# A change to a kernel

A Trainium2 kernel in Tile for eight cores. Each change is traced through the code before it is run; then its result is given, and at the end why.

## The inputs

From the reference program:

~~~python
D_MODEL = 1024
BATCH = 1
SEQ = 256
DEPTH = 1
NSA_HEADS = 8
NSA_KV_GROUPS = 2
NSA_HPG = NSA_HEADS // NSA_KV_GROUPS
NSA_HEAD_DIM = 64
NSA_WIDTH = NSA_HEADS * NSA_HEAD_DIM
NSA_KV_WIDTH = NSA_KV_GROUPS * NSA_HEAD_DIM
CMP_BLK = 32
CMP_STRIDE = 16
CMP_HID = 256
SEL_BLK = 64
N_SEL = 16
WINDOW = 512
Q_BLK = 128
ROPE_THETA = 10000.0
GDN_HEADS = 4
GDN_HEAD_DIM = 128
GDN_WIDTH = GDN_HEADS * GDN_HEAD_DIM
CONV_K = 4
GDN_CHUNK = 64
MIX_WIDTH = NSA_WIDTH + GDN_WIDTH
IN_SPLITS = (NSA_WIDTH, 6 * NSA_KV_WIDTH, 3 * NSA_HEADS, 3 * GDN_WIDTH, GDN_WIDTH, GDN_HEADS, GDN_HEADS)
IN_COLS = NSA_WIDTH + 6 * NSA_KV_WIDTH + 3 * NSA_HEADS + 4 * GDN_WIDTH + 2 * GDN_HEADS
PEER_HEADS = 8
PEER_TOPK = 16
N_KEYS = 128
N_EXPERTS = N_KEYS * N_KEYS
PEER_DKEY = 256
PEER_TBLK = 128
NEG_INF = -1e30
FORCE = 1e4
kernel_name = 'hybrid_nsa_gdn_peer'
_drawn_inputs = setup_float32
def setup_float32(seed: int = 0) -> dict:
    key = jax.random.key(0)
    ks = jax.random.split(key, 20)
    f32 = jnp.float32
    nrm = lambda k, shape, s: jax.random.normal(k, shape, f32) * s
    dt = jnp.exp(jax.random.uniform(ks[10], (DEPTH, GDN_HEADS), f32, math.log(1e-3), math.log(1e-1)))
    return {
        'x': nrm(ks[0], (BATCH, SEQ, D_MODEL), 1.0),
        'attn_norm': 1.0 + nrm(ks[1], (DEPTH, D_MODEL), 0.02),
        'w_in': nrm(ks[2], (DEPTH, D_MODEL, IN_COLS), D_MODEL ** -0.5),
        'nsa_q_gain': 1.0 + nrm(ks[3], (DEPTH, NSA_HEAD_DIM), 0.02),
        'nsa_k_gain': 1.0 + nrm(ks[4], (DEPTH, 3, NSA_HEAD_DIM), 0.02),
        'cmp_pos': nrm(ks[5], (DEPTH, 2, CMP_BLK, NSA_HEAD_DIM), 0.1),
        'cmp_w1': nrm(ks[6], (DEPTH, 2, CMP_BLK * NSA_HEAD_DIM, CMP_HID), (CMP_BLK * NSA_HEAD_DIM) ** -0.5),
        'cmp_w2': nrm(ks[7], (DEPTH, 2, CMP_HID, NSA_HEAD_DIM), CMP_HID ** -0.5),
        'gdn_conv': nrm(ks[8], (DEPTH, CONV_K, 3 * GDN_WIDTH), CONV_K ** -0.5),
        'gdn_a_log': jnp.log(jax.random.uniform(ks[9], (DEPTH, GDN_HEADS), f32, 1.0, 16.0)),
        'gdn_dt_bias': dt + jnp.log(-jnp.expm1(-dt)),
        'gdn_out_gain': 1.0 + nrm(ks[11], (DEPTH, GDN_HEAD_DIM), 0.02),
        'w_out': nrm(ks[12], (DEPTH, MIX_WIDTH, D_MODEL), MIX_WIDTH ** -0.5),
        'ffn_norm': 1.0 + nrm(ks[13], (DEPTH, D_MODEL), 0.02),
        'peer_w_query': nrm(ks[14], (DEPTH, D_MODEL, PEER_HEADS * PEER_DKEY), D_MODEL ** -0.5),
        'peer_subkeys': nrm(ks[15], (DEPTH, 2, N_KEYS, PEER_DKEY // 2), (PEER_DKEY // 2) ** -0.5),
        'peer_u': nrm(ks[16], (DEPTH, N_EXPERTS, D_MODEL), D_MODEL ** -0.5),
        'peer_v': nrm(ks[17], (DEPTH, N_EXPERTS, D_MODEL), 0.5),
    }
def setup_float32(seed=0):
    import zlib
    import numpy as np
    out = dict(_drawn_inputs(seed))
    spreads = {}
    factors = {'nsa_q_gain': 4.114, 'nsa_k_gain': 4.711}
    for name, (base, spread) in spreads.items():
        noise = np.random.default_rng([zlib.crc32(name.encode()), seed]).standard_normal(out[name].shape)
        drawn = base * np.exp(spread * noise) if base else spread * noise
        out[name] = jnp.asarray(drawn.astype(out[name].dtype))
    for name, factor in factors.items():
        out[name] = (out[name] * factor).astype(out[name].dtype)
    return out
def setup_inputs():
    return {k: jnp.asarray(v).astype(jnp.bfloat16) for k, v in setup_float32(0).items()}
~~~

## The kernel

This version passes the check below. Parts that the changes do not touch are left out, as marked.

~~~python
import contextlib
import math
import ml_dtypes
import numpy as np
import concourse.bass as bass
from concourse import mybir
F32 = mybir.dt.float32
BF = mybir.dt.bfloat16
F32R = mybir.dt.float32r
U16 = mybir.dt.uint16
ACT = mybir.ActivationFunctionType
ALU = mybir.AluOpType
# ... lines 13 to 22 left out
def _constants():
# ... lines 24 to 46 left out
    for tt in range(2):
        b["mc%d" % tt] = np.where((n[None] * 16 + 31 <= tt * 128 + p[:, None]) & (n[None] < 15), 0.0, NEG)
    b["bd16"] = (i // 16 == j // 16).astype(np.float32)
    for s in (32, 64, 128):
        b["lv%d" % s] = ((i // s == j // s) & (i // (s // 2) < j // (s // 2))).astype(np.float32)
    b["iota"] = np.broadcast_to(i, (128, 128)).astype(np.float32)
    def pack(d, dt):
        off, parts, at = {}, [], 0
        for k, v in d.items():
            off[k] = (at, at + v.shape[1])
            at += v.shape[1]
            parts.append(v.astype(np.float32))
# ... lines 59 to 64 stand in the diff
    out = outs[0]
    (foff, farr), (aoff, aarr), (boff, barr) = _constants()
    fdram, adram = nc.inline_tensor(farr, name="constf"), nc.inline_tensor(aarr, name="consta")
    bdram = nc.inline_tensor(barr, name="constb")
    mm = PE.matmul
    with tc.sbuf_pool(name="sb", bufs=1) as sb, tc.psum_pool(name="ps", bufs=1) as psp:
        tags = {"g8": 7, "ut": 4, "x0": 3, "x1": 3, "z0": 2, "z1": 2, "n15": 4, "oh": 2, "gx": 2, "ac": 2, "cf": 2, "pt": 2, "sh1": 1, "sh2": 2, "sh3": 1, "jx": 1}
# ... lines 72 to 76 left out
        def T(shape, dt, name, tag=None):
            pool = sb if name in keep or tag in ("g8", "ut") else phase[-1]
            if tag is None:
                return pool.tile(shape, dt, name=name)
            if tag == "t1":
                return pool.tile(shape, dt, name=name, bufs=2)
            return pool.tile(shape, dt, name=name, tag="tag_" + tag, bufs=tags[tag])
        def PS(tag, dt=F32):
            return psp.tile([128, 512 if dt == F32 else 1024], dt, name="b" + tag, tag=tag, bufs=banks[tag])
        def bc(col, n):
            return col.to_broadcast([128, n])
        def bmid(m, a):
            return m.rearrange("p (x b) -> p x b", x=1).to_broadcast([m.shape[0], a, m.shape[1]])
# ... lines 90 to 97 left out
        for tt in range(2):
            SY.dma_start(out=xt[:, tt, :], in_=xsrc[:, tt, :])
        ca = T(list(aarr.shape), BF, "ca")
        SC.dma_start(out=ca[:], in_=adram[:])
        gn = T([8, 2, 128], BF, "gn")
        SC.dma_start(out=gn[:, 0, :], in_=ins["attn_norm"][0].rearrange("(k p) -> k p", p=128))
# ... lines 104 to 106 left out
        def wl(dst, at, n):
            SY.dma_start(out=dst, in_=w_in[:, :, bass.ds(at, n)])
# ... lines 109 to 151 left out
        A = {k: ca[:, a:e] for k, (a, e) in aoff.items()}
        B = {k: cb[:, a:e] for k, (a, e) in boff.items()}
        Fc = {k: cf[:, a:e] for k, (a, e) in foff.items()}
        idb, onesb, idf = A["ident"], A["ones"], Fc["ident"]
# ... lines 156 to 165 left out
        def load_uv(lst, src, name, q):
            t = T([128, 4, 1024], BF, "%s%d" % (name, q), "g8")
            lst.append(t)
# ... lines 169 to 186 left out
        def more_v(e, q):
            if q == len(vload):
                vload.append(load_uv(v_nat, vsrc, "v", q))
# ... lines 190 to 193 left out
        GP.memset(eps[:], 1e-6)
        onec = T([128, 1], F32, "onec")
        GP.memset(onec[:], 1.0)
        mhalf = T([128, 2], F32, "mhalf")
        GP.memset(mhalf[:], -0.5)
        yy = T([128, 2, 128], BF, "yy")
        GP.memset(yy[:], 0.0)
        xc = T([128, 3, 260], F32R, "xc", "sh3")
        zf = T([128, 4], F32, "zf")
        GP.memset(zf[:], 0.0)
        for m in range(3):
            GP.tensor_copy(xc[:, m, 0:4], zf[:])
# ... lines 206 to 208 left out
        def weave(*gens):
            live = [[next(g), i, g] for i, g in enumerate(gens)]
            while live:
                live.sort(key=lambda e: e[:2])
                e = live[0]
                try:
                    e[0] = max(e[0], next(e[2]))
                except StopIteration:
                    live.pop(0)
# ... lines 218 to 231 left out
        def heat(count):
            pw = PS("n")
            for _ in range(2 * count):
                mm(pw[:, 0:256], lhsT=warm[:, 0:128], rhs=warm[:], start=True, stop=True)
        heat(5)
        for tt in range(2):
# ... lines 238 to 244 left out
            DVE.tensor_scalar(ss[:, tt : tt + 1], ss[:, tt : tt + 1], 1.0 / 1024, 1e-6, ALU.mult, ALU.add)
            GP.tensor_tensor(r[:, tt : tt + 1], ss[:, tt : tt + 1], mhalf[:, tt : tt + 1], ALU.pow)
        for k in range(4):
            SC.activation(xgh[:, k, :], xp(k), ACT.Copy, scale=ga32[:, k : k + 1])
            DVE.tensor_scalar(xgh[:, k + 4, :], xp(k + 4), ga32[:, k + 4 : k + 5], None, ALU.mult)
        for tt in range(2):
            DVE.tensor_scalar(dgh[:, tt, :], idb, r[:, tt : tt + 1], None, ALU.mult)
            DVE.scalar_tensor_tensor(dgl[:, tt, :], idb, r[:, tt : tt + 1], dgh[:, tt, :], ALU.mult, ALU.subtract)
        heat(2)
# ... lines 254 to 258 left out
        dgw = T([128, 12, 128], F32R, "dgw", "sh1")
        kq = T([128, 2, 256], BF, "kq")
        vT = T([128, 256], BF, "vT")
        def widen(m):
            (GP if m else DVE).tensor_tensor(dgw[:, m * 4 : m * 4 + 4, :], bmid(idb, 4), bin_(cw[:, m * 4 : m * 4 + 4], 128), ALU.mult)
        def conv4(m):
            p = PS("n" if m == 2 else "a")
            for j in range(4):
# ... lines 267 to 274 stand in the diff
        for m in range(3):
            PE.transpose(p[:, 4 * m : 4 * m + 4], cwn[:, m, :], idb[0:4, 0:4])
        DVE.tensor_copy(cols[:, 8:20], p[:, 0:12])
        for m in range(3):
            widen(m)
        pr = PS("g")
        for s, dg in enumerate((dgh, dgl)):
            mm(pr[:, 0:256], lhsT=onesb, rhs=dg[:].rearrange("p a b -> p (a b)"), start=s == 0, stop=s == 1)
        SC.activation(rbc[:], pr[:, 0:256], ACT.Copy)
# ... lines 284 to 294 left out
        yy_, last = {}, {}
# ... lines 296 to 299 left out
        ogf = T([128, 2], F32, "ogf")
        onr = T([128, 128], F32R, "onr")
        GP.tensor_copy(onr[:], onesb)
# ... lines 303 to 382 stand in the diff
                c_ = slice(c * 128, c * 128 + 128)
                pd = PS("a")
# ... lines 385 to 524 stand in the diff
            for k in range(8):
                PE.transpose(p3[:, k, :], u_nat[i // 4][:, i % 4, k * 128 : k * 128 + 128], idb)
            return i, p3
        def u_keep(turn, eng):
            i, p3 = turn
            o = uT[i // 4][:, :, (i % 4) * 128 : (i % 4) * 128 + 128]
            if eng is SC:
                SC.activation(o, p3, ACT.Copy)
# ... lines 533 to 557 left out
        def hidden(ph, jj, h, half):
            j_ = slice(jj * 64, jj * 64 + 64)
            for i in range(half * 16, half * 16 + 16):
                rhs = xin[j_, 0 : 2 - jj, half].rearrange("p s (n i) -> p i s n", i=16)[:, i % 16]
                out_ = ph[:, h * 32 : h * 32 + 32 - 16 * jj].rearrange("p (s n) -> p s n", n=16)
                mm(out_, lhsT=w1[half][j_, i % 16, h * 128 : h * 128 + 128], rhs=rhs, start=i == 0, stop=i == 31)
        def gelu(ph, jj):
            j_ = slice(2 * jj, 2 * jj + 2)
# ... lines 566 to 796 stand in the diff
        rep = T([128, 128, 16], BF, "rep")
        GP.tensor_copy(rep[:], bin_(B["iota"], 16))
        mixA = T([128, 8, 256], BF, "mixA")
        with tc.collective(replica_groups=GROUPS, shared_outs=[mixA[:]], sems=1) as cc:
            inc = cc.remote_dma_broadcast_einops(mixA[:], mixT[:], remote_sem=cc.sems[0], repeat="R p t -> S p R t")
# ... lines 802 to 816 left out
        io16 = B["iota"][:, 0:16]
# ... lines 818 to 830 left out
        def scores():
            yield 61.8
            px = [PS("a"), PS("a")]
            for tt in range(2):
# ... lines 835 to 838 left out
                SC.activation(pay[tt][:, 0:128], o, ACT.Copy, scale=gfs)
                DVE.scalar_tensor_tensor(pay[tt][:, 128:256], o, gfs, pay[tt][:, 0:128], ALU.mult, ALU.subtract)
# ... lines 841 to 847 left out
            with tc.collective(replica_groups=GROUPS, shared_outs=[x2A[0][:], x2A[1][:], sA[:]], sems=3) as cc:
                pat = "R p f -> S p R f"
# ... lines 850 to 864 left out
            SC.activation(resid[:].rearrange("p a b -> p (a b)"), p[:, 0:256], ACT.Copy)
# ... lines 866 to 872 left out
            def match(tt):
# ... lines 874 to 876 left out
                SC.activation(sS[tt][:].rearrange("p a b -> p (a b)"), p[:, 0:256], ACT.Copy)
# ... lines 878 to 882 left out
            SC.activation(qrs[0][:].rearrange("p a b -> p (a b)"), pqr[0][:, 0:256], ACT.Copy)
# ... lines 884 to 887 left out
            SC.activation(qrs[1][:].rearrange("p a b -> p (a b)"), pqr[1][:, 0:256], ACT.Copy)
            yield 71.9
            match(1)
        def norm():
            yield 67.0
            DVE.tensor_reduce(r2[:], sA[:].rearrange("p r t -> p t r"), AX.X, ALU.add)
            DVE.tensor_scalar(r2[:], r2[:], 1.0 / 1024, 1e-6, ALU.mult, ALU.add)
            GP.tensor_tensor(r2[:], r2[:], mhalf[:], ALU.pow)
            for q in range(1, 4):
                vload.append(load_uv(v_nat, vsrc, "v", q))
                for h in range(2):
                    GP.tensor_copy(v_nat[q][0:1, 2 * h, 0:1], r2[0:1, 0:1])
                    vload[q](SY, h)
            for tt in range(2):
                DVE.tensor_scalar(dg2[:, tt, :], idf, r2[:, tt : tt + 1], None, ALU.mult)
# ... lines 903 to 906 left out
            SC.activation(r2b[:].rearrange("p a b -> p (a b)"), pr2[:, 0:256], ACT.Copy)
# ... lines 908 to 961 left out
        def slots(tt):
# ... lines 963 to 967 left out
            with tc.collective(replica_groups=GROUPS, shared_outs=[sli[tt][:]], sems=1, stream="t%d" % tt) as cc:
                inc = cc.remote_dma_broadcast_einops(sli[tt][:], slo[:], remote_sem=cc.sems[0], rearrange="R k q (S c) -> S (R k) q c")
# ... lines 970 to 983 left out
        def exchange(tt):
            g = gin[tt]
            with tc.collective(replica_groups=GROUPS, shared_outs=[g[:]], sems=1, stream="t%d" % tt) as cc:
                inc = cc.remote_dma_broadcast_einops(
                    g[:].rearrange("p r i t -> p r (i t)"), gsd[tt][:].rearrange("p s i t -> p s (i t)"),
                    remote_sem=cc.sems[0], rearrange="R p S f -> S p R f")
# ... lines 990 to 1057 left out
        def scatter(tt):
# ... lines 1059 to 1061 left out
            with tc.collective(replica_groups=GROUPS, shared_outs=[prt[tt][:]], sems=1, stream="t%d" % tt) as cc:
                inc = cc.remote_dma_broadcast_einops(prt[tt][:], part[:], remote_sem=cc.sems[0], rearrange="R p S f -> S p R f")
                cc.wait_inc(cc.sems[0], inc, acquire=[prt[tt][:]])
        def total(tt):
# ... lines 1066 to 1069 left out
            with tc.collective(replica_groups=GROUPS, shared_outs=[res[tt][:]], sems=1, stream="t%d" % tt) as cc:
                inc = cc.remote_dma_broadcast_einops(res[tt][:], fin[tt][:], remote_sem=cc.sems[0], repeat="R p f -> S p R f")
# ... lines 1072 to 1089 left out
~~~

## The check

Each version is built for the chip and then run in the instruction-level simulator with its race detector on. The run must end, and the outputs must be finite and agree with the reference within bounds. A version can fail by a data race, a semaphore race, a deadlock, NaN or inf, wrong values, a read of memory that it has not written, or a refusal by the build. The simulator fills memory that was never written with NaN and refuses most reads of bytes that still belong to an earlier tile. Tile gives a tile its slot at its first write; tiles of one tag take their slots in the order in which the code first writes them, while other ready work may be reordered; a deadlock over slots is found when the kernel is built. The race detector takes semaphore waits and drains, with what follows from them, as order. Queue order serves between TensorE's matmuls and transposes, except in the row-tile case below; on another engine it does not order a compute instruction's write after an earlier compute instruction's read, whatever the distance. It also counts as data races, when nothing orders them, two engines on one PSUM bank and 32-partition quadrant, reads included; two matmuls from different row tiles of one tiling mode into one bank and quadrant; and two Pool instructions in which different Q7 cores both read or both write the same 16 partitions, the cores being counted from each operand's start partition. A wait on an engine's compute instruction covers its earlier compute instructions. Most reads of SBUF or PSUM bytes last written under another tensor's name are refused, padding included.

## Change 1, to the kernel above

~~~diff
--- before.py
+++ after.py
@@ -59,6 +59,7 @@
         return off, np.ascontiguousarray(np.concatenate(parts, 1).astype(dt))
     bf = ml_dtypes.bfloat16
     return pack(f, np.float32), pack(a, bf), pack(b, bf)
+PLAN = "llllllllllllllllllllllllllllllllllllllllllllllllllllllllllllllllllllllllllllllllllllllllllvvvvvvvvvvvvvvvvvvvvvvvvvvvvvvvvvvvvvvvvvvvvvvvvvvvvvvvvvvvvvvvvvvvvvvvvvvvvvvvvvvvvvvvvvvggggggggggggggggggggggggggggggggggggggggggggggggggggggggggggggggggggggggggggggggggggggggggssssssssssssssssssssssssssssssssssssssssssssssssssssssssssssssssssssssssssssssssssssssssss000000000000000000000000000000000000000000000000000000000000000000000000000000000000000000111111111111111111111111111111111111111111111111111111111111111111111111111111111111111111tttttttttttttttttttttttttttttttttttttttttttttttttttttttttttttttttttttttttttttttttttttttttteeeeeeeeeeeeeeeeeeeeeeeeeeeeeeeeeeeeeeeeeeeeeeeeeeeeeeeeeeeeeeeeeeeeeeeeeeeeeeeeeeeeeeeeeezzzzzzzzzzzzzzzzzzzzzzzzzzzzzzzzzzzzzzzzzzzzzzzzzzzzzzzzzzzzzzzzzzzzzzzzzzzzzzzzzzzzzzzzzzyyyyyyyyyyyyyyyyyyyyyyyyyyyyyyyyyyyyyyyyyyyyyyyyyyyyyyyyyyyyyyyyyyyyyyyyyyyyyyyyyyyyyyyyyyaaaaaaaaaaaaaaaaaaaaaaaaaaaaaaaaaaaaaaaaaaaaaaaaaaaaaaaaaaaaaaaaaaaaaaaaaaaaaaaaaaaaaaaaaappppppppppppppppppppppppppppppppppppppppppppppppppppppppppppppppppppppppppppppppppppppppppqqqqqqqqqqqqqqqqqqqqqqqqqqqqqqqqqqqqqqqqqqqqqqqqqqqqqqqqqqqqqqqqqqqqqqqqqqqqqqqqqqqqqqqqqqcccccccccccccccccccccccccccccccccccccccccccccccccccccccccccccccccccccccccccccccccccccccccckkkkkkkkkkkkkkkkkkkkkkkkkkkkkkkkkkkkkkkkkkkkkkkkkkkkkkkkkkkkkkkkkkkkkkkkkkkkkkkkkkkkkkkkkkmmmmmmmmmmmmmmmmmmmmmmmmmmmmmmmmmmmmmmmmmmmmmmmmmmmmmmmmmmmmmmmmmmmmmmmmmmmmmmmmmmmmmmmmmmuuuuuuuuuuuuuuuuuuuuuuuuuuuuuuuuuuuuuuuuuuuuuuuuuuuuuuuuuuuuuuuuuuuuuuuuuuuuuuuuuuuuuuuuuunnnnnnnnnnnnnnnnnnnnnnnnnnnnnnnnnnnnnnnnnnnnnnnnnnnnnnnnnnnnnnnnnnnnnnnnnnnnnnnnnnnnnnnnnn"
 def kernel(tc, ins, outs):
     nc = tc.nc
     PE, DVE, SC, GP, SY = nc.tensor, nc.vector, nc.scalar, nc.gpsimd, nc.sync
@@ -267,8 +268,9 @@
                 mm(p[:, 0:256], lhsT=dgw[:, m * 4 + j, :], rhs=xc[:, m, j : j + 256], start=j == 0, stop=j == 3)
             return p
         def lows():
+            yield
             for k in range(8):
-                yield (18.6, 19.0, 19.7, 20.3, 20.6, 23.1, 23.5, 24.3)[k]
+                yield
                 DVE.scalar_tensor_tensor(xgl[:, k, :], xp(k), ga32[:, k : k + 1], xgh[:, k, :], ALU.mult, ALU.subtract)
         chan_proj(0)
         p = PS("g", BF)
@@ -303,80 +305,111 @@
         def quad(ps):
             return ps[:].rearrange("p (a c b) -> p a c b", a=2, c=2)
         def values():
-            yield 20.5
+            yield
             chan.append(PS("n")[:, 0:256])
             chan_proj(2)
-            heat(2)
-            yield 21.5
+            yield
             DVE.tensor_tensor(xc[:, 2, 3:259], chan[2], rbc[:], ALU.mult)
-            yield 24.8
+            yield
             p = conv4(2)
+            yield
             sv = T([128, 384], F32, "sv", "n15")
             xv = T([128, 384], F32, "xv", "n15")
-            yield 25.2
+            yield
             DVE.tensor_scalar(sv[:, 0:256], p[:, 0:256], -85.0, None, ALU.max)
+            yield
             SC.activation(xv[:, 0:256], p[:, 0:256], ACT.Copy)
-            yield 27.0
+            yield
             SC.activation(sv[:, 0:256], sv[:, 0:256], ACT.Exp, scale=-1.0)
-            yield 27.7
+            yield
             SC.activation(sv[:, 0:256], sv[:, 0:256], ACT.Ln, bias=onec[:])
-            yield 28.25
+            yield
             SC.activation(sv[:, 0:256], sv[:, 0:256], ACT.Exp, scale=-1.0)
+            yield
             GP.tensor_tensor(vT[:], sv[:, 0:256], xv[:, 0:256], ALU.mult)
+            yield
+        gd = {}
+        IT = T([128, 2, 128], BF, "IT")
+        sc3 = T([128, 4], F32, "sc3")
+        Tu = [T([128, 128], BF, "Tu%d" % c) for c in range(2)]
         def gdn():
-            yield 18.5
+            yield
+            yield
             sqb = T([128, 2, 256], BF, "sqb")
             iur = T([128, 256], F32R, "iur")
             DVE.tensor_copy(iur[:], cf[:, 0:256])
+            yield
             idr, utr = iur[:, 0:128], iur[:, 128:256]
             ab = T([128, 2, 2], F32, "ab")
             hb32 = T([128, 2], F32, "hb32")
             DVE.tensor_copy(hb32[:], hb[:])
-            yield 19.1
+            yield
             DVE.tensor_tensor(sqb[:, 0], kq[:, 0], kq[:, 0], ALU.mult)
+            yield
             for tt in range(2):
                 DVE.tensor_scalar(tok[:, tt, 192:194], pab[:, tt * 2 : tt * 2 + 2], r[:, tt : tt + 1], None, ALU.mult)
+                yield
             DVE.tensor_scalar(ab[:, 0, :], tok[:, :, 192], hb32[:, 0:1], None, ALU.add)
+            yield
             DVE.tensor_scalar(ab[:, 1, :], tok[:, :, 193], -1.0, None, ALU.mult)
+            yield
             sp = T([128, 2, 2], F32, "sp")
             DVE.scalar_tensor_tensor(sp[:], ab[:], -1.0, ab[:], ALU.mult, ALU.min)
-            yield 19.5
+            yield
             DVE.tensor_tensor(sqb[:, 1], kq[:, 1], kq[:, 1], ALU.mult)
-            heat(1)
+            yield
             pkk = PS("a")
             pk = [pkk[:, 0:256], pkk[:, 256:512]]
             for c in range(2):
                 c_ = slice(c * 128, c * 128 + 128)
                 mm(pk[c].rearrange("p (a b) -> p a b", a=2), lhsT=kq[:, 0, c_], rhs=kq[:, :, c_], start=True, stop=True)
+                yield
             pst = PS("g")
             for a in range(2):
                 for c in range(2):
                     mm(pst[:, a * 2 + c : a * 2 + c + 1], lhsT=sqb[:, a, c * 128 : c * 128 + 128], rhs=onesb[:, 0:1], start=True, stop=True)
-            yield 20.8
+                    yield
+            yield
             ea = T([128, 1], F32, "ea")
             SC.activation(sp[:], sp[:], ACT.Exp)
+            yield
             SC.activation(sp[:], sp[:], ACT.Ln, bias=onec[:])
+            yield
             SC.activation(ea[:], hb32[:, 1:2], ACT.Exp)
+            yield
             lr = T([128, 4], F32, "lr")
             SC.activation(lr[:], pst[:, 0:4], ACT.Ln, bias=eps[:])
+            yield
             DVE.scalar_tensor_tensor(sp[:], ab[:], 0.0, sp[:], ALU.max, ALU.add)
+            yield
             vv = T([128, 4, 2], F32R, "vv")
             DVE.tensor_scalar(vv[:, 0, :], sp[:, 0, :], ea[:], -1.0, ALU.mult, ALU.mult)
+            yield
             lk = T([128, 2], F32, "lk")
             DVE.tensor_scalar(vv[:, 2, :], lr[:, 0:2], 0.5, None, ALU.mult)
+            yield
             DVE.tensor_scalar(lk[:], lr[:, 0:2], -0.5, None, ALU.mult)
+            yield
             DVE.tensor_scalar(vv[:, 3, :], lr[:, 2:4], -0.5, math.log(128**-0.5), ALU.mult, ALU.add)
+            yield
             bL = T([128, 2], F32, "bL")
             DVE.scalar_tensor_tensor(vv[:, 1, :], sp[:, 1, :], -1.0, lk[:], ALU.mult, ALU.add)
+            yield
             DVE.scalar_tensor_tensor(bL[:], sp[:, 1, :], -1.0, lk[:], ALU.mult, ALU.add)
+            yield
             pgc = PS("g")
             mm(pgc[:, 0:2], lhsT=utr, rhs=vv[:, 0, :], start=True, stop=True)
+            yield
             mm(pgc[:, 2:4], lhsT=onr[:], rhs=vv[:, 0, :], start=True, stop=True)
+            yield
             gc = T([128, 4], F32, "gc")
             DVE.tensor_copy(gc[:], pgc[:, 0:4])
+            yield
             bU = T([128, 2], F32, "bU")
             DVE.tensor_tensor(bU[:], lk[:], gc[:, 0:2], ALU.subtract)
+            yield
             DVE.tensor_tensor(bL[:], bL[:], gc[:, 0:2], ALU.add)
+            yield
             Dm = T([128, 2, 3, 128], F32, "Dm")
             eg = T([128, 128], F32, "eg")
             for c in range(2):
@@ -385,140 +418,183 @@
                 nq = 3 + c
                 pd4 = pd[:, 0 : nq * 128].rearrange("p (q n) -> p q n", q=nq)
                 mm(pd4, lhsT=bc(vv[:, 0, c : c + 1], 128), rhs=bmid(utr, nq), start=True, stop=False)
+                yield
                 mm(pd4, lhsT=idb, rhs=cb[:, 0 : nq * 128].rearrange("p (q n) -> p q n", q=nq), start=False, stop=False)
+                yield
                 for q, kind in enumerate((1, 2, 3, 3)[:nq]):
                     mm(pd4[:, q], lhsT=bc(vv[:, kind, c : c + 1], 128), rhs=idr, start=False, stop=q == nq - 1)
+                    yield
                 SC.activation(Dm[:, c, 0, :], pd4[:, 0], ACT.Exp, bias=bU[:, c : c + 1])
+                yield
                 SC.activation(Dm[:, c, 1, :], pd4[:, 1], ACT.Exp, bias=bL[:, c : c + 1], scale=-1.0)
+                yield
                 SC.activation(Dm[:, c, 2, :], pd4[:, 2], ACT.Exp, bias=bU[:, c : c + 1])
+                yield
                 if c:
                     SC.activation(eg[:], pd4[:, 3], ACT.Exp)
-                yield 21.9 + 0.6 * c
-            IT = T([128, 2, 128], BF, "IT")
-            Ad, X, Al = [], [], []
-            for c in range(2):
-                yield 23.8 + 1.0 * c
-                AU = T([128, 2, 128], F32R, "AU%d" % c)
-                DVE.tensor_tensor(AU[:], bmid(pk[c][:, 0:128], 2), Dm[:, c, 0:2, :], ALU.mult)
-                ad = T([128, 2, 128], F32R, "Ad%d" % c)
-                DVE.tensor_tensor(ad[:], AU[:], bmid(B["bd16"], 2), ALU.mult)
-                x = T([128, 2, 2, 128], F32R, "X%d" % c, "x%d" % c)
-                al = {}
-                for s in (32, 64, 128):
-                    al[s] = T([128, 128], F32R, "Al%d_%d" % (s, c))
-                    GP.tensor_tensor(al[s][:], AU[:, 1], B["lv%d" % s], ALU.mult)
-                Ad.append(ad)
-                X.append(x)
-                Al.append(al)
+                    yield
+                yield
+            gd.update(bU=bU, bL=bL, gc=gc, sp=sp, Dm=Dm, pk=pk, eg=eg, sqb=sqb)
+        def inverse(c):
+            yield
+            pk, Dm = gd["pk"], gd["Dm"]
+            AU = T([128, 2, 128], F32R, "AU%d" % c)
+            DVE.tensor_tensor(AU[:], bmid(pk[c][:, 0:128], 2), Dm[:, c, 0:2, :], ALU.mult)
+            yield
+            Ad = T([128, 2, 128], F32R, "Ad%d" % c)
+            DVE.tensor_tensor(Ad[:], AU[:], bmid(B["bd16"], 2), ALU.mult)
+            yield
+            x = T([128, 2, 2, 128], F32R, "X%d" % c, "x%d" % c)
+            al = {}
+            for s in (32, 64, 128):
+                al[s] = T([128, 128], F32R, "Al%d_%d" % (s, c))
+                GP.tensor_tensor(al[s][:], AU[:, 1], B["lv%d" % s], ALU.mult)
+                yield
+            q4 = quad(PS("a"))
+            for a in range(2):
+                mm(q4[:, a, 0], lhsT=Ad[:, 1 - a], rhs=Ad[:, a], start=True, stop=True)
+                yield
+            SC.activation(x[:, :, 0, :], q4[:, :, 0], ACT.Copy)
+            yield
+            DVE.tensor_tensor(x[:, :, 1, :], bmid(idf, 2), Ad[:], ALU.subtract)
+            yield
+            DVE.tensor_tensor(IT[:, c, :], pk[c][:, 128:256], Dm[:, c, 2, :], ALU.mult)
+            yield
+            for lvl in range(3):
                 q4 = quad(PS("a"))
+                y = T([128, 2, 2, 128], F32R, "X%d" % c, "x%d" % c)
                 for a in range(2):
-                    mm(q4[:, a, 0], lhsT=Ad[c][:, 1 - a], rhs=Ad[c][:, a], start=True, stop=True)
-                SC.activation(X[c][:, :, 0, :], q4[:, :, 0], ACT.Copy)
-                DVE.tensor_tensor(x[:, :, 1, :], bmid(idf, 2), ad[:], ALU.subtract)
-                DVE.tensor_tensor(IT[:, c, :], pk[c][:, 128:256], Dm[:, c, 2, :], ALU.mult)
-            for lvl in range(3):
-                for c in range(2):
-                    yield 25.4 + 0.9 * lvl + 0.6 * c
-                    x = X[c]
-                    q4 = quad(PS("a"))
+                    if lvl < 2:
+                        mm(q4[:, a], lhsT=x[:, 1 - a, 0], rhs=x[:, a], start=True, stop=True)
+                        yield
+                    else:
+                        mm(q4[:, a, 1], lhsT=x[:, 1 - a, 0], rhs=x[:, a, 1], start=True, stop=True)
+                        yield
+                if lvl < 2:
+                    SC.activation(y[:, :, 0, :], q4[:, :, 0], ACT.Copy)
+                    yield
+                DVE.tensor_tensor(y[:, :, 1, :], x[:, :, 1, :], q4[:, :, 1], ALU.add)
+                yield
+                x = y
+            R = x[:, :, 1, :]
+            for s in (32, 64, 128):
+                pz = PS("a")
+                Z = T([128, 128], F32R, "Z%d" % c, "z%d" % c)
+                mm(pz[:, 0:128], lhsT=al[s][:], rhs=R[:, 0], start=True, stop=True)
+                yield
+                SC.activation(Z[:], pz[:, 0:128], ACT.Copy)
+                yield
+                pr = quad(PS("a"))
+                mm(pr[:, 0, 0], lhsT=R[:, 1], rhs=Z[:], start=True, stop=True)
+                yield
+                if s < 128:
+                    mm(pr[:, 1, 0], lhsT=Z[:], rhs=R[:, 1], start=True, stop=True)
+                    yield
                     y = T([128, 2, 2, 128], F32R, "X%d" % c, "x%d" % c)
-                    for a in range(2):
-                        if lvl < 2:
-                            mm(q4[:, a], lhsT=x[:, 1 - a, 0], rhs=x[:, a], start=True, stop=True)
-                        else:
-                            mm(q4[:, a, 1], lhsT=x[:, 1 - a, 0], rhs=x[:, a, 1], start=True, stop=True)
-                    if lvl < 2:
-                        SC.activation(y[:, :, 0, :], q4[:, :, 0], ACT.Copy)
-                    DVE.tensor_tensor(y[:, :, 1, :], x[:, :, 1, :], q4[:, :, 1], ALU.add)
-                    X[c] = y
-            sc3 = T([128, 4], F32, "sc3")
+                    DVE.tensor_tensor(y[:, :, 1, :], R, pr[:, :, 0], ALU.subtract)
+                    yield
+                    R = y[:, :, 1, :]
+                else:
+                    DVE.tensor_tensor(Tu[c][:], R[:, 0], pr[:, 0, 0], ALU.subtract)
+                    yield
+        def scales():
+            yield
+            bU, bL, gc, sp, eg = (gd[k] for k in ("bU", "bL", "gc", "sp", "eg"))
             DVE.tensor_tensor(sc3[:, 0:1], gc[:, 2:3], bU[:, 0:1], ALU.add)
+            yield
             DVE.tensor_copy(sc3[:, 1:2], bL[:, 1:2])
+            yield
             DVE.tensor_scalar(sc3[:, 2:4], sp[:, 1, :], -1.0, None, ALU.mult)
+            yield
             SC.activation(sc3[:], sc3[:], ACT.Exp)
-            R = [X[c][:, :, 1, :] for c in range(2)]
-            Tu = [T([128, 128], BF, "Tu%d" % c) for c in range(2)]
-            yy_["sc3"] = sc3
+            yield
             GP.tensor_tensor(qd1[:], kq[:, 1, 128:256], eg[:], ALU.mult)
-            for li, s in enumerate((32, 64, 128)):
-                for c in range(2):
-                    yield 28.0 + 1.1 * li + 0.5 * c
-                    pz = PS("a")
-                    Z = T([128, 128], F32R, "Z%d" % c, "z%d" % c)
-                    mm(pz[:, 0:128], lhsT=Al[c][s][:], rhs=R[c][:, 0], start=True, stop=True)
-                    SC.activation(Z[:], pz[:, 0:128], ACT.Copy)
-                    yield 28.4 + 1.1 * li + 0.5 * c
-                    pr = quad(PS("a"))
-                    mm(pr[:, 0, 0], lhsT=R[c][:, 1], rhs=Z[:], start=True, stop=True)
-                    if s < 128:
-                        mm(pr[:, 1, 0], lhsT=Z[:], rhs=R[c][:, 1], start=True, stop=True)
-                        y = T([128, 2, 2, 128], F32R, "X%d" % c, "x%d" % c)
-                        DVE.tensor_tensor(y[:, :, 1, :], R[c], pr[:, :, 0], ALU.subtract)
-                        R[c] = y[:, :, 1, :]
-                    else:
-                        DVE.tensor_tensor(Tu[c][:], R[c][:, 0], pr[:, 0, 0], ALU.subtract)
+            yield
+        def gdn_end():
+            yield
+            sqb = gd["sqb"]
             vn = T([128, 2, 128], BF, "vn")
             S1 = T([128, 128], BF, "S1")
             w1T = T([128, 128], BF, "w1T")
-            yield 31.5
+            yield
             pv0 = PS("a")
             mm(pv0[:, 0:128], lhsT=Tu[0][:], rhs=vb[:, 0, :], start=True, stop=True)
+            yield
             DVE.tensor_copy(vn[:, 0, :], pv0[:, 0:128])
+            yield
             pw1 = PS("a")
             mm(pw1[:, 0:128], lhsT=kb1[:], rhs=Tu[1][:], start=True, stop=True)
+            yield
             SC.activation(w1T[:], pw1[:, 0:128], ACT.Copy, scale=-1.0)
-            yield 32.2
+            yield
             pw2 = PS("a")
             mm(pw2[:, 0:128], lhsT=kd0[:], rhs=vn[:, 0, :], start=True, stop=True)
+            yield
             DVE.tensor_copy(S1[:], pw2[:, 0:128])
-            yield 32.8
+            yield
             pu1 = PS("a")
             mm(pu1[:, 0:128], lhsT=Tu[1][:], rhs=vb[:, 1, :], start=True, stop=False)
+            yield
             mm(pu1[:, 0:128], lhsT=w1T[:], rhs=S1[:], start=False, stop=True)
+            yield
             DVE.tensor_copy(vn[:, 1, :], pu1[:, 0:128])
-            yield 33.4
+            yield
             po = PS("a")
             po2 = [po[:, 0:128], po[:, 128:256]]
             mm(po2[0][:, 0:128], lhsT=IT[:, 0, :], rhs=vn[:, 0, :], start=True, stop=True)
+            yield
             mm(po2[1][:, 0:128], lhsT=qd1[:], rhs=S1[:], start=True, stop=False)
+            yield
             mm(po2[1][:, 0:128], lhsT=IT[:, 1, :], rhs=vn[:, 1, :], start=False, stop=True)
+            yield
             os_ = T([128, 2], F32, "os_")
             for c in range(2):
                 SC.activation(sqb[:, 0, c * 128 : c * 128 + 128], po2[c], ACT.Square, accum_out=os_[:, c : c + 1])
-            yield 34.2
+                yield
+            yield
             DVE.tensor_scalar(os_[:], os_[:], 1.0 / 128, 1e-6, ALU.mult, ALU.add)
+            yield
             GP.tensor_tensor(os_[:], os_[:], mhalf[:], ALU.pow)
+            yield
             yy_["po2"], yy_["os"] = po2, os_
         kd0 = T([128, 128], BF, "kd0")
         kb1 = T([128, 128], BF, "kb1")
         vb = T([128, 2, 128], BF, "vb")
         qd1 = T([128, 128], BF, "qd1")
         def turned():
-            yield 28.7
-            sc3 = yy_["sc3"]
+            yield
+            yield
             pt = PS("g", BF)
             for c in range(2):
                 c_ = slice(c * 128, c * 128 + 128)
                 PE.transpose(pt[:, c_], kq[:, 0, c_], idb)
+                yield
                 PE.transpose(pt[:, 256 + c * 128 : 384 + c * 128], vT[:, c_], idb)
+                yield
             for at, e, dst, a, s in ((29.05, DVE, vb[:, 0, :], 256, 2), (29.55, SC, kb1[:], 128, 1), (30.15, SC, kd0[:], 0, 0), (30.65, DVE, vb[:, 1, :], 384, 3)):
-                yield at
+                yield
                 if e is SC:
                     SC.activation(dst, pt[:, a : a + 128], ACT.Copy, scale=sc3[:, s : s + 1])
+                    yield
                 else:
                     DVE.tensor_scalar(dst, pt[:, a : a + 128], sc3[:, s : s + 1], None, ALU.mult)
+                    yield
         def gdn_tail():
-            yield 35.8
+            yield
             po2, os_ = yy_["po2"], yy_["os"]
             for c in range(2):
                 DVE.scalar_tensor_tensor(yy[:, c, 64:128], po2[c][:, 0:64], os_[:, c : c + 1], gz[:, c, :], ALU.mult, ALU.mult)
+                yield
             DVE.tensor_copy(ogf[64:128, 0:1], ogb[64:128, :])
+            yield
             DVE.tensor_copy(ogf[:, 1:2], gfb[:])
-            yield 36.4
+            yield
             py = PS("a", BF)
             for c in range(2):
                 PE.transpose(py[:, c * 128 : c * 128 + 128], yy[:, c, :], idb)
+                yield
             SC.activation(mixT[64:128, :], py[64:128, 0:256], ACT.Copy, scale=ogf[64:128, 0:1])
+            yield
         def u_turn(i, tag="u"):
             p = PS(tag, BF)
             p3 = p[:].rearrange("p (k e) -> p k e", k=8)
@@ -566,231 +642,308 @@
             ph3 = ph[:, 0:64].rearrange("p (h n) -> p h n", h=2)
             if jj == 0:
                 SC.activation(hs[:], ph3, ACT.Copy)
+                yield
                 for h in range(2):
                     DVE.scalar_tensor_tensor(hx[:, h, :], hs[:, h, 16:31], hs[:, h, 15:16], hs[:, h, 0:15], ALU.add, ALU.add)
+                    yield
             else:
                 for h in range(2):
                     DVE.tensor_scalar(hx[:, 2 + h, :], ph3[:, h, 0:15], ph3[:, h, 15:16], None, ALU.add)
+                    yield
             DVE.tensor_tensor(h2_[:, j_], hx[:, j_], hx[:, j_], ALU.mult)
+            yield
             DVE.tensor_scalar(h2_[:, j_], h2_[:, j_], 0.044715 * c2, c2, ALU.mult, ALU.add)
+            yield
             DVE.tensor_tensor(h3_[:, j_], h2_[:, j_], hx[:, j_], ALU.mult)
+            yield
             SC.activation(h3_[:, j_], h3_[:, j_], ACT.Exp, scale=-1.0)
+            yield
         def gelu2(jj):
             j_ = slice(2 * jj, 2 * jj + 2)
             DVE.tensor_scalar(h3_[:, j_], h3_[:, j_], 1.0, None, ALU.add)
+            yield
             DVE.reciprocal(h3_[:, j_], h3_[:, j_])
+            yield
             DVE.tensor_tensor(hg[:, j_], hx[:, j_], h3_[:, j_], ALU.mult)
+            yield
         def second(jj):
             pc = PS("u")
             for h in range(2):
                 mm(pc[0:15, 0:64], lhsT=hg[:, jj * 2 + h, :], rhs=w2f[:, jj, h, :], start=h == 0, stop=h == 1)
             return pc
         def compress_k():
-            yield 23.7
+            yield
             GP.memset(xin[:, 1, :, 240:256], 0.0)
+            yield
             pkc = PS("u")
             for s, xx in enumerate((xgh, xgl)):
                 for k in range(8):
                     if k % 4 == 0:
-                        yield 23.8 + 1.1 * s + 0.11 * k
+                        yield
                     mm(pkc[:, 0:256], lhsT=Wc[:, k, 0:128], rhs=xx[:, k, :], start=(s == 0 and k == 0), stop=(s == 1 and k == 7))
-            yield 25.9
+            yield
             kcv = T([128, 256], F32, "kcv")
             DVE.tensor_tensor(kcv[:], pkc[:, 0:256], rbc[:], ALU.mult)
-            yield 26.6
+            yield
             for h in range(2):
                 SC.activation(xin[:, 0, h, 0:240], kcv[:, h * 16 : h * 16 + 240], ACT.Copy)
+                yield
                 GP.tensor_tensor(xin[0:64, 1, h, 0:240], kcv[0:64, h * 16 : h * 16 + 240], xin[0:64, 0, h, 0:240], ALU.subtract)
-            yield 26.8
+                yield
+            yield
             p = PS("u", BF)
             PE.transpose(p[:, 0:32], cpos[:].rearrange("i j d -> i (j d)"), idb[0:32, 0:32])
+            yield
             DVE.tensor_copy(xin[:, 0, :, 240:256], p[:, 0:32].rearrange("p (h i) -> p h i", h=2))
+            yield
             GP.tensor_copy(w2f[:], w2b[:])
+            yield
             GP.tensor_tensor(cg[:, 0, :], Fc["ccos"][0:16, :], kcg[0:16, :], ALU.mult)
+            yield
             GP.tensor_tensor(cg[:, 1, :], Fc["csin"][0:16, :], kcg[0:16, :], ALU.mult)
+            yield
             ph = PS("u")
             for g in range(4):
-                yield 28.2 + 0.5 * g
+                yield
                 hidden(ph, 0, g // 2, g % 2)
-            yield 30.4
-            gelu(ph, 0)
-            yield 31.2
-            gelu2(0)
-            yield 31.9
+                yield
+            yield
+            yield from gelu(ph, 0)
+            yield
+            yield from gelu2(0)
+            yield
             pc = second(0)
-            yield 32.4
+            yield
             SC.activation(kcs[0:15, :], pc[0:15, 0:64], ACT.Square, accum_out=kss[0:15, :])
+            yield
             for a in range(2):
                 DVE.tensor_tensor(kcy[0:15, a, :], pc[0:15, 0:64], cg[0:15, a, :], ALU.mult)
+                yield
             SC.activation(kss[0:15, :], kss[0:15, :], ACT.Ln, scale=1.0 / 64, bias=eps[0:15, :])
+            yield
             SC.activation(kss[0:15, :], kss[0:15, :], ACT.Exp, scale=-0.5)
+            yield
             DVE.tensor_tensor(kcr[0:15, 0:32], kcy[0:15, 0, 0:32], kcy[0:15, 1, 32:64], ALU.subtract)
+            yield
             DVE.tensor_tensor(kcr[0:15, 32:64], kcy[0:15, 0, 32:64], kcy[0:15, 1, 0:32], ALU.add)
+            yield
             DVE.tensor_scalar(dk[0:15, 0:15], idf[0:15, 0:15], kss[0:15, :], None, ALU.mult)
-            yield 33.3
+            yield
             p = PS("g")
             mm(p[0:64, 0:15], lhsT=kcr[0:15, :], rhs=dk[0:15, 0:15], start=True, stop=True)
+            yield
             DVE.tensor_copy(kcT[:, 0:15], p[0:64, 0:15])
-            yield 35.15
+            yield
             pcs = PS("u")
             pc3 = pcs[:, 0:32].rearrange("p (t n) -> p t n", t=2)
             for tt in range(2):
                 mm(pc3[:, tt, 0:15], lhsT=qT[:, tt * 128 : tt * 128 + 128], rhs=kcT[:, 0:15], start=True, stop=False)
+                yield
                 mm(pc3[:, tt, 0:15], lhsT=idb, rhs=B["mc%d" % tt][:, 0:15], start=False, stop=True)
-            yield 35.7
+                yield
+            yield
             DVE.tensor_reduce(nm[:, :, 2], pc3[:, :, 0:15], AX.X, ALU.max, negate=True)
+            yield
             for tt in range(2):
                 last["c"] = SC.activation(Pc[:, tt, 0:15], pc3[:, tt, 0:15], ACT.Exp, bias=nm[:, tt, 2:3], accum_out=zs[:, tt, 2:3])
-            yield 36.9
+                yield
+            yield
             DVE.reciprocal(ft[:, :, 2], zs[:, :, 2])
+            yield
             DVE.tensor_tensor(ft[:, :, 2], ft[:, :, 2], gate[:, :, 0], ALU.mult)
+            yield
             DVE.tensor_tensor(ft[:, :, 2], ft[:, :, 2], Fc["anyc"], ALU.mult)
+            yield
             for tt in range(2):
                 DVE.tensor_scalar(Pcb[:, tt, 0:15], Pc[:, tt, 0:15], ft[:, tt, 2:3], None, ALU.mult)
-            yield 37.3
+                yield
+            yield
             pct = PS("u", BF)
             for tt in range(2):
                 PE.transpose(pct[0:15, tt * 128 : tt * 128 + 128], Pcb[:, tt, 0:15], idb)
-            yield 37.7
+                yield
+            yield
             DVE.tensor_copy(pcT[0:15].rearrange("p a b -> p (a b)"), pct[0:15, 0:256])
+            yield
         def compress_v():
-            yield 31.3
+            yield
             ph = PS("u")
             for g in range(4):
-                yield 31.3 + 0.45 * g
+                yield
                 hidden(ph, 1, g // 2, g % 2)
-            yield 33.6
-            gelu(ph, 1)
-            yield 34.4
-            gelu2(1)
-            yield 35.3
+                yield
+            yield
+            yield from gelu(ph, 1)
+            yield
+            yield from gelu2(1)
+            yield
             pc = second(1)
-            yield 36.2
+            yield
             SC.activation(vc[0:15, :], pc[0:15, 0:64], ACT.Copy)
+            yield
         cosg = T([128, 2, 3, 64], F32, "cosg")
         sing = T([128, 2, 3, 64], F32, "sing")
         vsw = T([128, 2, 2, 64], BF, "vsw")
         def gates():
-            yield 29.5
+            yield
+            yield
             pz = PS("u")
             for tt in range(2):
                 for k in range(8):
                     if k % 4 == 0:
-                        yield 29.6 + 0.8 * tt + 0.1 * k
+                        yield
                     mm(pz[:, tt * 195 : tt * 195 + 195], lhsT=xgh[:, k, tt * 128 : tt * 128 + 128], rhs=Wt[:, k, 194:389], start=k == 0, stop=k == 7)
-            yield 31.1
+            yield
             SC.activation(tok[:, 0, 194:389], pz[:, 0:195], ACT.Copy, scale=r[:, 0:1])
+            yield
             DVE.tensor_scalar(tok[:, 1, 194:389], pz[:, 195:390], r[:, 1:2], None, ALU.mult)
-            yield 31.6
+            yield
             SC.activation(sg[:], tok[:, :, 194:261], ACT.Exp, scale=-1.0)
+            yield
             DVE.tensor_scalar(sg[:], sg[:], 1e37, None, ALU.min)
-            yield 32.2
+            yield
             SC.activation(sg[:], sg[:], ACT.Ln, bias=onec[:])
+            yield
             SC.activation(sg[:], sg[:], ACT.Exp, scale=-1.0)
+            yield
             GP.tensor_tensor(gz[:], sg[:, :, 3:67], tok[:, :, 197:261], ALU.mult)
+            yield
             GP.tensor_copy(vsw[:].rearrange("p t a d -> p t (a d)"), tok[:, :, 261:389])
+            yield
         def attend():
+            yield
             GP.tensor_scalar(qkg[:, 0, :], qkg[:, 0, :], 0.125, None, ALU.mult)
+            yield
             for tt in range(2):
                 for nm_, dst in (("cos", cosg), ("sin", sing)):
                     GP.tensor_tensor(dst[:, tt], bmid(Fc[nm_][:, tt * 64 : tt * 64 + 64], 3), qkg[:], ALU.mult)
+                    yield
             ptok = [PS("n"), PS("n")]
             for tt in range(2):
                 t_ = slice(tt * 128, tt * 128 + 128)
                 for s in range(2):
                     for k in range(8):
                         if k % 4 == 0:
-                            yield 26.1 + 1.8 * tt + 0.9 * s + 0.11 * k
+                            yield
                         mm(ptok[tt][:, 0:192], lhsT=(xgh, xgl)[s][:, k, t_], rhs=Wt[:, k, 0:192], start=(k == 0 and s == 0), stop=(k == 7 and s == 1))
             ms = T([128, 2, 3], F32, "ms")
             sqt = T([128, 2, 192], F32, "sqt", "n15")
-            yield 28.0
+            yield
             SC.activation(tok[:, 0, 0:192], ptok[0][:, 0:192], ACT.Copy, scale=r[:, 0:1])
+            yield
             SC.activation(sqt[:, 0], tok[:, 0, 0:192], ACT.Square)
-            yield 29.8
+            yield
             DVE.tensor_scalar(tok[:, 1, 0:192], ptok[1][:, 0:192], r[:, 1:2], None, ALU.mult)
+            yield
             SC.activation(sqt[:, 1], tok[:, 1, 0:192], ACT.Square)
+            yield
             DVE.tensor_reduce(ms[:], sqt[:].rearrange("p t (a d) -> p t a d", a=3), AX.X, ALU.add)
-            yield 30.5
+            yield
             SC.activation(ms[:], ms[:], ACT.Ln, scale=1.0 / 64, bias=eps[:])
+            yield
             SC.activation(ms[:], ms[:], ACT.Exp, scale=-0.5)
+            yield
             yc = T([128, 2, 3, 64], F32, "yc", "n15")
             ys = T([128, 2, 3, 64], F32, "ys", "n15")
             rp = T([128, 2, 3, 64], F32, "rp", "n15")
             half = lambda t, h: t[:].rearrange("p t a (h d) -> p (t a) h d", h=2)[:, :, h, :]
             t384 = lambda t: t[:].rearrange("p t a d -> p t (a d)")
-            yield 30.3
+            yield
             DVE.tensor_tensor(t384(ys), tok[:, :, 0:192], t384(sing), ALU.mult)
-            yield 30.8
+            yield
             DVE.tensor_tensor(t384(yc), tok[:, :, 0:192], t384(cosg), ALU.mult)
-            yield 31.3
+            yield
             DVE.tensor_tensor(half(rp, 0), half(yc, 0), half(ys, 1), ALU.subtract)
+            yield
             DVE.tensor_tensor(half(rp, 1), half(yc, 1), half(ys, 0), ALU.add)
-            yield 32.0
+            yield
             DVE.tensor_tensor(rp[:].rearrange("p t a d -> p (t a) d"), rp[:].rearrange("p t a d -> p (t a) d"), bin_(ms[:].rearrange("p t a -> p (t a)"), 64), ALU.mult)
+            yield
             kT = T([64, 2, 256], F32, "kT", "sh3")
             pq, pkk = PS("n"), PS("n")
             pkk3 = pkk[:].rearrange("p (a t) -> p a t", a=2)
-            yield 32.5
+            yield
             for tt in range(2):
                 t_ = slice(tt * 128, tt * 128 + 128)
                 PE.transpose(pq[0:64, t_], rp[:, tt, 0, :], idf)
+                yield
                 for a in range(2):
                     PE.transpose(pkk3[0:64, a, t_], rp[:, tt, 1 + a, :], idf)
+                    yield
             SC.activation(qT[:], pq[0:64, 0:256], ACT.Copy)
+            yield
             DVE.tensor_copy(kT[:], pkk3[0:64])
-            Pf = T([128, 2, 2, 256], F32, "Pf", "sh1")
-            Pb = T([128, 2, 2, 256], BF, "Pb")
-            pT = T([128, 6, 128], BF, "pT")
-            yield 33.5
-            sps = [PS("n"), PS("n")]
-            for tt in (1, 0):
+            yield
+            at_.update(kT=kT, Pf=T([128, 2, 2, 256], F32, "Pf", "sh1"), Pb=T([128, 2, 2, 256], BF, "Pb"))
+        at_ = {}
+        pT = T([128, 6, 128], BF, "pT")
+        def soft(tt):
+                yield
+                kT, Pf, Pb = (at_[k] for k in ("kT", "Pf", "Pb"))
+                ps_ = PS("n")
                 L = 128 * (tt + 1)
                 t_ = slice(tt * 128, tt * 128 + 128)
-                s3 = sps[tt][:, 0 : 2 * L].rearrange("p (a l) -> p a l", a=2)
+                s3 = ps_[:, 0 : 2 * L].rearrange("p (a l) -> p a l", a=2)
                 mm(s3, lhsT=qT[:, t_], rhs=kT[:, :, 0:L], start=True, stop=False)
+                yield
                 mm(s3[:, :, tt * 128 : L], lhsT=idb, rhs=bmid(B["mcau"], 2), start=False, stop=True)
-                yield 35.6 - 0.7 * tt
+                yield
                 DVE.tensor_reduce(nm[:, tt, 0:2], s3, AX.X, ALU.max, negate=True)
+                yield
                 for a in range(2):
                     last["s"] = SC.activation(Pf[:, tt, a, 0:L], s3[:, a, :], ACT.Exp, bias=nm[:, tt, a : a + 1], accum_out=zs[:, tt, a : a + 1])
-            pnt = PS("n", BF)
-            for tt in (1, 0):
-                L = 128 * (tt + 1)
-                yield 36.9 - 0.8 * tt
+                    yield
                 DVE.reciprocal(ft[:, tt, 0:2], zs[:, tt, 0:2])
+                yield
                 DVE.tensor_tensor(ft[:, tt, 0:2], ft[:, tt, 0:2], gate[:, tt, 1:3], ALU.mult)
+                yield
                 for a in range(2):
                     DVE.tensor_scalar(Pb[:, tt, a, 0:L], Pf[:, tt, a, 0:L], ft[:, tt, a : a + 1], None, ALU.mult)
+                    yield
+                pnt = PS("n", BF)
                 for a in range(2):
                     for b in range(tt + 1):
-                        ix = 2 * tt + a * (tt + 1) + b
+                        ix = a * (tt + 1) + b
                         PE.transpose(pnt[:, ix * 128 : ix * 128 + 128], Pb[:, tt, a, b * 128 : b * 128 + 128], idb)
-            yield 37.6
-            SC.activation(pT[:].rearrange("p a b -> p (a b)"), pnt[:, 0:768], ACT.Copy)
+                        yield
+                SC.activation(pT[:, 2 * tt : 4 * tt + 2].rearrange("p a b -> p (a b)"), pnt[:, 0 : 256 * tt + 256], ACT.Copy)
+                yield
+        def mixes():
+            yield
             SC.preload_act_table_set("gelu_apprx_tanh_and_others")
-            yield 38.2
+            yield
             pov = PS("n")
             for tt in range(2):
                 o = pov[0:64, tt * 128 : tt * 128 + 128]
                 mm(o, lhsT=vc[0:15, :], rhs=pcT[0:15, tt, :], start=True, stop=False)
+                yield
                 for a in range(2):
                     for b in range(tt + 1):
                         mm(o, lhsT=vsw[:, b, a, :], rhs=pT[:, 2 * tt + a * (tt + 1) + b, :], start=False, stop=(a == 1 and b == tt))
-            yield 39.0
+                        yield
+            yield
             DVE.tensor_copy(mixT[0:64, :], pov[0:64, 0:256])
+            yield
         skT = T([128, 2, 128], F32, "skT")
         def turns():
+            yield
             for i, (t, e, tag) in enumerate(((33.35, SC, "u"), (39.1, DVE, "u"), (39.2, SC, "u"), (39.3, DVE, "n"), (39.4, DVE, "n"))):
-                yield t
+                yield
                 u_keep(u_turn(i, tag), e)
         def keys_turned():
-            yield 36.0
+            yield
             p = PS("g", BF)
             for hf in range(2):
                 PE.transpose(p[:, hf * 128 : hf * 128 + 128], skn[:, hf, :], idb)
+                yield
             SC.activation(skT[:].rearrange("p a b -> p (a b)"), p[:, 0:256], ACT.Copy)
-        weave(lows(), values(), gdn(), compress_k(), compress_v(), gates(), attend(), turned(), gdn_tail(), turns(), keys_turned())
+            yield
+        parts = {
+            "l": lows(), "v": values(), "g": gdn(), "0": inverse(0), "1": inverse(1), "s": scales(), "t": turned(), "e": gdn_end(), "y": gdn_tail(),
+            "k": compress_k(), "c": compress_v(), "z": gates(), "a": attend(), "p": soft(0), "q": soft(1), "m": mixes(), "u": turns(), "n": keys_turned(),
+        }
+        for c in PLAN:
+            next(parts[c], None)
         pools[0].__exit__(None, None, None)
         pools.append(tc.sbuf_pool(name="pd", bufs=1, reuse_waits="tile"))
         phase.append(pools[1].__enter__())
~~~

### Trace

1. Hunks, in the diff's order.
- `PLAN`: a module string of single-letter runs, roughly 85 to 95 of each letter. The runs go l, v, g, s, 0, 1, t, e, z, y, a, p, q, c, k, m, u, n.
- `lows`: bare yields in place of times; writes `xgl`.
- `values`: bare yields, one `heat(2)` removed; PSUM tag "n", SBUF tag "n15", writes `vT`.
- `gdn`: split into `gdn`, `inverse(c)`, `scales` and `gdn_end`, with results carried in the dict `gd`; `IT`, `sc3`, `Tu` hoisted; tags "a", "g", x0/x1, z0/z1.
- `turned`, `gdn_tail`: bare yields; `sc3` is now a closure variable.
- `gelu`, `gelu2`: become generators, called with `yield from`.
- `compress_k`, `compress_v`, `gates`: bare yields; tag "u", buffers `xin`, `w2f`, `hx`, `hg`, `vc`, `pcT`.
- `attend`: split into `attend`, `soft(tt)` and `mixes`, sharing `at_` and `pT`; tags "n", sh1, sh3.
- Driver: `for c in PLAN: next(parts[c], None)` replaces `weave`.

2. What does the new driver issue? Each `next` advances one named generator to its next yield. A run of one letter drives that part until it ends, after which `next(..., None)` does nothing. The program order is therefore part after part, if each run is long enough for its part.

3. Are the runs long enough? `gdn` is the longest of the early parts. It has 18 yields through the `pst` matmuls and the bare yield after them, then 16 through `bL`, making 34. The c=0 trip adds 2+3+3+1 = 9 and the c=1 trip adds 2+4+3+1+1 = 11, so 54 in all. The 55th `next` runs `gd.update`, inside a run of more than 80. `compress_k` has about 71 yields and also ends inside its run. No part is cut short, and `gd` is filled before `s`, `0` and `1` read it.

4. Names in the early parts. `scales` reads `bU, bL, gc, sp, eg`, all put in by `gd.update`. `inverse(c)` reads `gd["pk"]` and `gd["Dm"]`, then writes `IT` and `Tu[c]`. `turned` reads `sc3`, whose columns 0:1, 1:2 and 2:4 are written in `scales` before the Exp over all four. It also reads `vT`, written in `values`. `qd1`, `kd0`, `kb1` and `vb` are created further down the function but before any `next` call. Order l, v, g, s, 0, 1, t, e satisfies these reads.

5. Does holding `pkk` exhaust tag "a"? `pkk` stays live until `inverse(1)` reads `pk[1][:, 128:256]`. The entry for `banks["a"]` is left out; `px = [PS("a"), PS("a")]` later reads as two tiles together. With two slots, one is left to rotate. `inverse(0)` copies or combines each `q4`, `pz` and `pr` into SBUF before it needs the next, so one free slot carries it. `po` is held from `gdn_end` to `gdn_tail`, where `py` needs one more. Two slots serve.

6. SBUF tags. x0 has 3 slots: the first `x`, then `y` three times, then two more in the merge levels; each step needs only the old and the new. z0 has 2. In n15 with 4 slots, `sv` and `xv` end at the `vT` product, and `sqt`, `yc`, `ys`, `rp` make four. `kT` takes sh3 after `xc` was last read by `conv4(2)` in `values`. `Pf` takes sh1 after `dgw`, whose last read is the same convolution. No cycle appears.

7. Parts z, y, a, p, q. `gdn_tail` reads `gz`; `gates` writes it by `GP.tensor_tensor(gz[:], sg[:, :, 3:67], ...)`, and z precedes y. `soft` takes `kT`, `Pf` and `Pb` from `at_`, filled at the end of `attend`; a precedes p and q. `soft(0)` writes `pT[:, 0:2]` from 256 columns, and `soft(1)` writes `pT[:, 2:6]` from 512; the counts agree. The definition of `gate` is left out. These orders hold as far as the lines show.

8. Next come c and then k. Does `compress_v` need anything that `compress_k` makes? It starts with `hidden(ph, 1, g // 2, g % 2)`. For `jj` = 1, `j_` is 64:128 and the moving operand is `xin[j_, 0 : 2 - jj, half]`, that is `xin[64:128, 0:1, half]`. The printed writer of those bytes is in `compress_k`: `SC.activation(xin[:, 0, h, 0:240], kcv[...], ACT.Copy)`, with columns 240:256 from `DVE.tensor_copy(xin[:, 0, :, 240:256], ...)`.

9. First trip of `compress_v` by hand: g = 0 gives h = 0, half = 0, i = 0. The `rearrange` with i=16 picks element 0 of each group of 16, so columns 0, 16, ..., 240 of `xin[64:128, 0, 0]`. At this moment no `next(parts["k"])` has run, since every c of `PLAN` stands before the first k. Neither columns 0:240 nor 240:256 have been written by the printed lines.

10. Could an earlier line fill `xin`? Its allocation lies in left-out lines, so an initial fill there is not shown. The contents are the projection `kcv`, formed from `pkc` and `rbc` only inside `compress_k`. Even a zero fill would leave the value branch computed from wrong data. Before the change, the yield times 26.6 and 26.8 of `compress_k` against 31.3 of `compress_v` kept the right order; the bare yields carry no such order.

11. Can Tile repair this by reordering? It tracks dependencies in program order. The later `SC.activation` into `xin` becomes a write after the matmul's read, so it is held behind that read and does not feed it.

12. The same fault appears a second time: `second(1)` multiplies by `w2f[:, jj, h, :]`, while `GP.tensor_copy(w2f[:], w2b[:])` stands in `compress_k`, again issued later.

13. Remaining parts. `mixes` reads `vc` from c and `pcT` from k, both before m. `compress_k` reads `qT` from `attend` and `gate`, both earlier. `u` and `n` use tiles prepared outside these parts. No second kind of fault shows.

14. Weighing: the read of `xin` before its write follows from the fixed string and holds on every schedule. The matmul of the first `hidden(ph, 1, ...)` would meet memory never written, before any wrong value could be compared. A refusal by the build for a tile read before its first write, or a stuck slot, is a lesser possibility; wrong values would need an unseen fill. The forecast is a read of unwritten memory.

Verdict before the run: it reads memory that it has not written, or goes out of bounds (chance of passing: 3 in 100).

### Result

The version read memory that it had not written, or went out of bounds.

~~~text
concourse.bass_interp.WorkerFailure: Worker process crashed during simulation: 1 (exit code 1), 2 (exit code 1), 3 (exit code 1), 4 (exit code 1), 5 (exit code 1), 6 (exit code 1), 7 (exit code 1), 8 (exit code 1)
Worker 1 raised RuntimeError: Attempt to read data for sbuf tensor xin_373 (id: 89) accessed memory that's potentially conflicting with
- junk_214 (line 84, id: 47)
(The other workers' errors are in this exception's `raised`, and on stderr.)
~~~

## Trying a fix

Steps 8 to 10 and 12 found it: `xin_373` is read by `hidden(ph, 1, ...)` while its bytes still belong to `junk_214`, since run c of `PLAN` precedes k. The repair must run `compress_k` first; exchanging the two keys does that, for `w2f` too.

~~~diff
--- before.py
+++ after.py
@@ -941,5 +941,5 @@
         parts = {
             "l": lows(), "v": values(), "g": gdn(), "0": inverse(0), "1": inverse(1), "s": scales(), "t": turned(), "e": gdn_end(), "y": gdn_tail(),
-            "k": compress_k(), "c": compress_v(), "z": gates(), "a": attend(), "p": soft(0), "q": soft(1), "m": mixes(), "u": turns(), "n": keys_turned(),
+            "c": compress_k(), "k": compress_v(), "z": gates(), "a": attend(), "p": soft(0), "q": soft(1), "m": mixes(), "u": turns(), "n": keys_turned(),
         }
         for c in PLAN:
~~~

Run c now writes `xin` and `w2f` before run k reads them; `qT` comes from run a, and `vc` and `pcT` both precede `mixes`. `compress_k` has 71 yields and needs 72 calls, which a run of roughly 85 to 95 letters covers. Tag "u" is taken one tile after another. What remains is a second fault behind the first, such as a lifetime conflict among tiles whose placement is left out; that is less likely than a pass. Chance of passing: 72 in 100.

The patched version passed the check.

The pass confirms that running `compress_k` before `compress_v` cures the fault (not run on a chip). It exchanges the code order of two whole parts, although only the writes of `xin` and `w2f` had to come before their reads in `compress_v`; it gives up only that the letters c and k name their parts as before. The forecast's "71 yields and needs 72 calls" is false: the code has 69 yields and needs 70 calls. No run tested the `w2f` fault alone. No other printed place needs mending.

## Why change 1 failed

The code's order decides it: Tile takes dependencies in program order, so a fill issued later cannot feed an earlier read, and the checker refuses most reads of bytes that still belong to an earlier tile, this matmul's read of `xin` among them. Before the change, `weave` kept the order by its times. A chip would be harmed too: the matmuls would multiply leftover bytes and `vc` would be wrong (not run).

The trace in hindsight. The forecast before the run was right. Steps 8 and 9 decided it. One false count: step 3's "about 71 yields" for `compress_k`; the code gives 69, still inside its run. Its 54 for `gdn` recounts correctly. Step 14's "memory never written" is off: the message reports bytes that still belonged to an earlier tile. Step 10's "The contents are the projection `kcv`" holds only for columns 0:240; columns 240:256 come from the transpose of `cpos`. Step 10 left open an unseen fill of `xin`; the refusal settles that none covered the bytes read. The `w2f` fault of step 12 is real by the code but was not reached; the patched version lacks it, since `compress_k` now ends before `compress_v` starts. Where steps 5 and 7 leaned on left-out lines for the "a" slots and `gate`, the patched version, with the same code there, shows only that the slots given suffice and that `gate` is in order.

To carry over. When timed interleaving is replaced by an explicit order of generators, list for each part every buffer it reads and confirm that its write is issued before the read in that order, including shared inputs prepared inside a sibling part; where each part runs to its end at once, the writer's part must come first.
